# A change to a kernel

A Trainium2 kernel in Tile for eight cores. Each change is traced through the code before it is run; then its result is given, and at the end why.

## The inputs

From the reference program:

~~~python
D_MODEL = 1024
BATCH = 1
SEQ = 256
DEPTH = 2
CHUNK = 64
QBLK = 128
N_ATTN_HEADS = 8
ATTN_HEAD_DIM = 64
N_IDX_HEADS = 8
IDX_HEAD_DIM = 64
TOPK_MAX = 256
N_GLA_HEADS = 4
GLA_HEAD_K = 64
GLA_HEAD_V = 128
GLA_GATE_RANK = 16
GLA_GATE_TAU = 16.0
D_FF = 2816
PLE_DIM = 256
EPS = 1e-6
ATTN_W = N_ATTN_HEADS * ATTN_HEAD_DIM
IDX_Q_W = N_IDX_HEADS * IDX_HEAD_DIM
GLA_K_W = N_GLA_HEADS * GLA_HEAD_K
GLA_V_W = N_GLA_HEADS * GLA_HEAD_V
SPLIT_SIZES = (ATTN_W, ATTN_W, ATTN_W, IDX_Q_W, IDX_HEAD_DIM, N_IDX_HEADS,
               GLA_K_W, GLA_K_W, GLA_V_W, GLA_V_W, GLA_GATE_RANK, D_MODEL, D_MODEL)
W_IN = 5720
kernel_name = "hybrid_dsa_gla_macaron_ple"
_drawn_inputs = setup_float32
def setup_float32(seed: int = 0) -> dict:
    key = jax.random.key(0)
    ks = jax.random.split(key, 24)
    nrm = lambda k, shape, fan: jax.random.normal(k, shape, jnp.float32) * (fan ** -0.5)
    gain = lambda k, shape: 1.0 + 0.01 * jax.random.normal(k, shape, jnp.float32)
    L = DEPTH
    return {
        "x": jax.random.normal(ks[0], (BATCH, SEQ, D_MODEL), jnp.float32),
        "p": jax.random.normal(ks[1], (DEPTH, BATCH, SEQ, PLE_DIM), jnp.float32),
        "w_in": nrm(ks[2], (L, D_MODEL, W_IN), D_MODEL),
        "gla_gate_w2": nrm(ks[3], (L, GLA_GATE_RANK, GLA_K_W), GLA_GATE_RANK),
        "gla_gate_b": 0.1 * jax.random.normal(ks[4], (L, GLA_K_W), jnp.float32),
        "gla_norm": gain(ks[5], (L, GLA_HEAD_V)),
        "w_branch_a": nrm(ks[6], (L, ATTN_W, D_MODEL), ATTN_W),
        "w_branch_b": nrm(ks[7], (L, GLA_V_W, D_MODEL), GLA_V_W),
        "w_out": nrm(ks[8], (L, D_MODEL, D_MODEL), D_MODEL),
        "norm_ff1": gain(ks[9], (L, D_MODEL)),
        "norm_mix": gain(ks[10], (L, D_MODEL)),
        "norm_ff2": gain(ks[11], (L, D_MODEL)),
        "norm_ple": gain(ks[12], (L, D_MODEL)),
        "ff1_w_gate": nrm(ks[13], (L, D_MODEL, D_FF), D_MODEL),
        "ff1_w_up": nrm(ks[14], (L, D_MODEL, D_FF), D_MODEL),
        "ff1_w_down": nrm(ks[15], (L, D_FF, D_MODEL), D_FF),
        "ff2_w_gate": nrm(ks[16], (L, D_MODEL, D_FF), D_MODEL),
        "ff2_w_up": nrm(ks[17], (L, D_MODEL, D_FF), D_MODEL),
        "ff2_w_down": nrm(ks[18], (L, D_FF, D_MODEL), D_FF),
        "ple_w_proj": nrm(ks[19], (L, PLE_DIM, D_MODEL), PLE_DIM),
        "ple_w_gate": nrm(ks[20], (L, D_MODEL, D_MODEL), D_MODEL),
        "norm_final": gain(ks[21], (D_MODEL,)),
    }
def setup_float32(seed=0):
    import zlib
    import numpy as np
    out = dict(_drawn_inputs(seed))
    spreads = {}
    factors = {'gla_gate_b': 3.043,
     'gla_norm': 8.0,
     'norm_ff1': 4.909,
     'norm_mix': 3.511,
     'norm_ff2': 8.0,
     'norm_ple': 8.0,
     'norm_final': 5.49}
    for name, (base, spread) in spreads.items():
        noise = np.random.default_rng([zlib.crc32(name.encode()), seed]).standard_normal(out[name].shape)
        drawn = base * np.exp(spread * noise) if base else spread * noise
        out[name] = __import__('jax').numpy.asarray(drawn.astype(out[name].dtype))
    for name, factor in factors.items():
        out[name] = (out[name] * factor).astype(out[name].dtype)
    return out
def setup_inputs():
    return {k: jnp.asarray(v).astype(jnp.bfloat16) for k, v in setup_float32(0).items()}
~~~

## The kernel

This version passes the check below. Parts that the changes do not touch are left out, as marked.

~~~python
import ml_dtypes
import numpy as np
import concourse.bass as bass
from concourse import mybir
# ... lines 5 to 10 stand in the diff
G = [list(range(8))]
ALL = ("core_a", "core_b", "hbm")
L, S, D, R8, NR = 2, 256, 1024, 8, 32
FT = D // 128
DFF = 352
KT = ((0, 128), (128, 128), (256, 96))
EPS = 1e-6
NEG = -1.0e30
INADM = -2.0e30
# ... lines 20 to 38 left out
def _tables():
# ... lines 40 to 48 left out
    causal2 = np.concatenate([causal, causal], 1)
    f16 = np.concatenate(u, 1).astype(np.float16)
    sel = np.zeros((128, 32), np.float32)
    sel[np.arange(128), np.arange(128) % 32] = 1
    bmask = np.zeros((128, 16), np.float32)
    for p in range(128):
        bmask[p, 2 * (p // 32)] = 1
        bmask[p, 8 + 2 * (p // 32) + 1] = 1
    f32 = np.concatenate([causal2, sel, bmask], 1).astype(np.float32)
# ... lines 58 to 60 left out
    return f16, f32, adm
def kernel(tc, ins, outs):
    nc = tc.nc
    out = outs[0]
    pid = nc.sync.partition_id()
    t16, t32, tadm = _tables()
    d_id = nc.inline_tensor(np.eye(128, dtype=np.float16), "c_id16")
    d_idb = nc.inline_tensor(np.eye(128).astype(ml_dtypes.bfloat16), "c_idb")
    d16 = nc.inline_tensor(t16, "c_f16")
# ... lines 70 to 76 stand in the diff
            return ap.tile(shape, dt, name=name, tag=name, **({"bufs": bufs} if bufs else {}))
        idb = cp.tile([128, 128], BF, name="idb")
        nc.sync.dma_start(out=idb[:], in_=d_idb[:, :])
        xrow = cp.tile([32, D], BF, name="xrow")
        nc.sync.dma_start(out=xrow[:], in_=ins["x"][0, :, :])
        NV = 4 * L + 1
        grow = cp.tile([NV * 8, 128], BF, name="grow")
        for j, nm in enumerate(("norm_ff1", "norm_mix", "norm_ff2", "norm_ple")):
            nc.scalar.dma_start(out=grow[j * L * 8:(j + 1) * L * 8, :],
                                in_=ins[nm][:, :].rearrange("l (k p) -> (l k) p", p=128))
        nc.scalar.dma_start(out=grow[4 * L * 8:NV * 8, :], in_=ins["norm_final"][:].rearrange("(k p) -> k p", p=128))
        Wt = {}
        queue = []
        def want(key, shape, bufs, parts):
            def alloc():
                if key not in Wt:
                    Wt[key] = wp.tile(shape, BF, name=key[0] + "_t", tag=key[0] if key[0] not in ("g1", "g2") else "g", bufs=bufs)
                return Wt[key]
            for cost, fn in parts:
                queue.append((cost, key, alloc, fn))
        def pump(anchor, us):
            while queue and us > 0:
                cost, _, alloc, fn = queue.pop(0)
                last[0] = anchor
                us -= cost
                t = alloc()
                for d in fn(t):
                    if anchor is not None:
                        tc.add_manual_dep(d.ins, anchor.ins.name, mybir.DependencyInfo(
                            mybir.DependencyClass.Sync, mybir.DependencyReason.DATA), reason="pace")
        last = [None]
        def W(key):
            while any(q[1] == key for q in queue):
                pump(last[0], 0.01)
# ... lines 111 to 113 left out
        def ff_gu(l, f):
            def half(nm, off, k0):
                def fn(t):
                    return [nc.sync.dma_start(out=t[:, k0:k0 + 4, off:off + DFF],
                                              in_=kp(ins[f"{f}_w_{nm}"][l, :, :])[:, k0:k0 + 4, :])]
                return fn
            want(("gu", l, f), [128, 8, 2 * DFF], 3,
                 [(1.1, half("gate", 0, 0)), (1.1, half("gate", 0, 4)), (1.1, half("up", DFF, 0)), (1.1, half("up", DFF, 4))])
        def ff_dn(l, f):
            src = ins[f"{f}_w_down"]
            want(("dn", l, f), [128, 3, D], 2, [
                (1.5, lambda t: [nc.sync.dma_start(out=t[:, 0:2, :], in_=src[l, 0:256, :].rearrange("(k p) f -> p k f", p=128))]),
# ... lines 126 to 133 left out
        def mix_own(l):
            w = ins["w_in"]
            def cols(off, n, at, mul=None):
                m = n if mul is None else mul
                def fn(t):
                    return [nc.sync.dma_start(out=t[:, :, at:at + n], in_=kp(w[l, :, bass.ds(off, n)]))]
# ... lines 140 to 142 left out
            want(("win", l), [128, 8, 784], 2, [
# ... lines 144 to 149 left out
        def mix_out(l):
            want(("wbr", l), [128, 8, 128], 2, [(1.5, lambda t: [
                nc.sync.dma_start(out=t[0:64, :, :], in_=ins["w_branch_a"][l, :, :].rearrange("(r p) f -> p r f", p=64)),
                nc.sync.dma_start(out=t[64:128, :, :], in_=ins["w_branch_b"][l, :, :].rearrange("(r p) f -> p r f", p=64))])])
            want(("wo", l), [128, D], 2, [(0.8, lambda t: [nc.sync.dma_start(out=t[:], in_=ins["w_out"][l, :, :])])])
        def ple(l):
            want(("pw", l), [128, 2, D], 1, [(1.5, lambda t: [
                nc.sync.dma_start(out=t[:], in_=kp(ins["ple_w_proj"][l, :, :]))])])
            want(("pg", l), [128, 8, D], 1, [
                (1.5, (lambda k: lambda t: [nc.sync.dma_start(out=t[:, k:k + 2, :], in_=kp(ins["ple_w_gate"][l, :, :])[:, k:k + 2, :])])(k))
                for k in (0, 2, 4, 6)])
        for l in range(L):
            ff_gu(l, "ff1")
            ff_dn(l, "ff1")
# ... lines 164 to 166 left out
            ff_gu(l, "ff2")
            ff_dn(l, "ff2")
            ple(l)
        pump(None, 4.3)
        id16 = cp.tile([128, 128], FP, name="id16")
        nc.sync.dma_start(out=id16[:], in_=d_id[:, :])
        pump(None, 2.0)
        prow = cp.tile([32, L, 256], BF, name="prow")
        nc.sync.dma_start(out=prow[:], in_=ins["p"][:, 0, :, :].rearrange("l r f -> r l f"))
        nrow = cp.tile([32, 128], BF, name="nrow")
        nc.vector.memset(nrow[:], 0.0)
        nc.sync.dma_start(out=nrow[0:L, 64:128], in_=ins["gla_norm"][:, :])
        w2 = cp.tile([33, L, 64], BF, name="w2")
        nc.vector.memset(w2[:], 0.0)
        nc.sync.dma_start(out=w2[0:16, :, :], in_=ins["gla_gate_w2"][:, :, :].rearrange("l k f -> k l f"))
        nc.sync.dma_start(out=w2[32:33, :, :], in_=ins["gla_gate_b"][:, :].rearrange("(o l) f -> o l f", o=1))
        c16 = cp.tile([128, 2, 512], FP, name="c16")
        c32 = cp.tile([128, 304], F32, name="c32")
        adm = cp.tile([32, 256], F32, name="adm")
# ... lines 186 to 206 stand in the diff
        nc.vector.tensor_copy(gains[:].rearrange("p a b -> p (a b)"), gp[:, 0:NV * 8])
# ... lines 208 to 295 stand in the diff
                nc.vector.scalar_tensor_tensor(wsel[:, 8 * j:8 * j + 8], piw[:, 0:8], 512.0 ** -0.5, bmask[:, 8 * j:8 * j + 8],
                                               OP.mult, OP.mult, accum_out=iwv[:, j:j + 1])
# ... lines 298 to 315 stand in the diff
                m8 = T([32, 8], F32, "m8")
                nc.vector.max(m8[:], wk[:])
# ... lines 318 to 389 stand in the diff
            nc.gpsimd.tensor_tensor(qo[H], q2[:, :, 64:128], E[H, :, 320:384], OP.mult)
            nc.gpsimd.tensor_tensor(ko[H], k2[:, :, 0:64], E[H, :, 256:320], OP.mult)
            nc.gpsimd.tensor_tensor(qs[H], q2[:, 1, :], E[H, 1, 384:512], OP.mult)
            pks = pp.tile([128, 1024], FP, name="pks", tag="ps")
# ... lines 394 to 412 stand in the diff
            nc.tensor.matmul(po[:, 128:256], qs[H, :], st[H], start=False, stop=True)
            os_ = T([128, 2, 128], F32, "os")
            nc.scalar.copy(os_[:], po[:, 0:256].rearrange("p (a b) -> p a b", a=2))
            ssq = T([128, 2], F32, "ssq")
# ... lines 417 to 492 stand in the diff
        nc.vector.tensor_copy(gnT[:], npn[:, 0:32])
        ppp = pp.tile([128, 1024], BF, name="ppp", tag="ps")
        for l in range(L):
            for k in range(2):
# ... lines 497 to 504 stand in the diff
                    nc.tensor.matmul(ppe[:, ft * NR:(ft + 1) * NR], pw[:, k, ft * 128:(ft + 1) * 128], pT[:, 2 * l + k, :],
# ... lines 506 to 547 stand in the diff
~~~

## The check

Each version is built for the chip and then run in the instruction-level simulator with its race detector on. The run must end, and the outputs must be finite and agree with the reference within bounds. A version can fail by a data race, a semaphore race, a deadlock, NaN or inf, wrong values, a read of memory that it has not written, or a refusal by the build. The simulator fills memory that was never written with NaN and refuses most reads of bytes that still belong to an earlier tile. Tile gives a tile its slot at its first write; tiles of one tag take their slots in the order in which the code first writes them, while other ready work may be reordered; a deadlock over slots is found when the kernel is built. The race detector takes semaphore waits and drains, with what follows from them, as order. Queue order serves between TensorE's matmuls and transposes, except in the row-tile case below; on another engine it does not order a compute instruction's write after an earlier compute instruction's read, whatever the distance. It also counts as data races, when nothing orders them, two engines on one PSUM bank and 32-partition quadrant, reads included; two matmuls from different row tiles of one tiling mode into one bank and quadrant; and two Pool instructions in which different Q7 cores both read or both write the same 16 partitions, the cores being counted from each operand's start partition. A wait on an engine's compute instruction covers its earlier compute instructions. Most reads of SBUF or PSUM bytes last written under another tensor's name are refused, padding included.

## Change 1, to the kernel above

~~~diff
--- before.py
+++ after.py
@@ -5,6 +5,7 @@
 BF = mybir.dt.bfloat16
 FP = mybir.dt.float16
 F32 = mybir.dt.float32
+I32 = mybir.dt.int32
 AF = mybir.ActivationFunctionType
 OP = mybir.AluOpType
 AX = mybir.AxisListType
@@ -70,7 +71,7 @@
     d32 = nc.inline_tensor(t32, "c_f32")
     dadm = nc.inline_tensor(tadm, "c_adm")
     with tc.sbuf_pool(name="const", bufs=1) as cp, tc.sbuf_pool(name="wts", bufs=2) as wp, \
-            tc.sbuf_pool(name="act", bufs=1) as ap, tc.psum_pool(name="ps", bufs=8) as pp:
+            tc.sbuf_pool(name="act", bufs=1) as ap, tc.psum_pool(name="ps", bufs=7) as pp, tc.psum_pool(name="wps", bufs=1) as wpp:
         def ps(name):
             return pp.tile([128, 512], F32, name=name, tag="ps")
         def T(shape, dt, name, bufs=None):
@@ -186,21 +187,17 @@
         nc.sync.dma_start(out=c16[:], in_=d16[:, :].rearrange("p (b f) -> p b f", b=2))
         nc.sync.dma_start(out=c32[:], in_=d32[:, :])
         nc.sync.dma_start(out=adm[:], in_=dadm[bass.ds(pid, 1), :, :].rearrange("o p f -> (o p) f"))
-        causal2, sel, bmask = c32[:, 0:256], c32[:, 256:288], c32[:, 288:304]
+        causal2, bmask = c32[:, 0:256], c32[:, 288:304]
+        sel16 = cp.tile([128, 32], FP, name="sel16")
+        nc.vector.tensor_copy(sel16[:], c32[:, 256:288])
+        idf = cp.tile([128, 128], F32, name="idf")
+        nc.vector.tensor_copy(idf[:], id16[:])
+        epst = cp.tile([128, 1], F32, name="epst")
+        nc.vector.memset(epst[:], EPS)
+        pwarm = wpp.tile([128, 512], F32, name="pwarm")
+        nc.scalar.preload_act_table_set("natural_log_exp_and_others")
         onesm = cp.tile([128, 128], BF, name="onesm")
         nc.vector.memset(onesm[:], 1.0 / D)
-        mhalf = cp.tile([128, NR], F32, name="mhalf")
-        nc.vector.memset(mhalf[:], -0.5)
-        def ag(dst, src, pat="R p f -> S p R f"):
-            with tc.collective(replica_groups=G, shared_outs=[dst], sems=1) as cc:
-                (recv,) = cc.sems
-                inc = cc.remote_dma_broadcast_einops(dst, src, remote_sem=recv, repeat=pat)
-                cc.wait_inc(recv, inc, acquire=[dst])
-        def a2a(dst, src):
-            with tc.collective(replica_groups=G, shared_outs=[dst], sems=1) as cc:
-                (recv,) = cc.sems
-                inc = cc.remote_dma_broadcast_einops(dst, src, remote_sem=recv, rearrange="R p S f -> S p R f")
-                cc.wait_inc(recv, inc, acquire=[dst])
         gp = pp.tile([128, 512], BF, name="gp", tag="ps")
         nc.tensor.transpose(gp[:, 0:NV * 8], grow[:], idb[0:NV * 8, 0:NV * 8])
         gains = cp.tile([128, NV, 8], F32, name="gains")
@@ -208,88 +205,146 @@
         xp = pp.tile([128, 512], BF, name="xp", tag="ps")
         for k in range(FT):
             nc.tensor.transpose(xp[:, k * NR:(k + 1) * NR], xrow[:, k * 128:(k + 1) * 128], idb[0:32, 0:32])
-        x = T([128, FT, NR], F32, "x", 3)
-        nc.vector.tensor_copy(x[:].rearrange("p k r -> p (k r)"), xp[:, 0:256])
-        def norm(x_, gi, name, dt=FP):
-            sq = T([128, FT, NR], BF, "sq")
-            nc.scalar.activation(sq[:], x_[:], AF.Square)
-            xg = T([128, FT, NR], F32, "xg")
-            nc.vector.tensor_tensor(xg[:], x_[:], gains[:, gi, :].unsqueeze(2).to_broadcast([128, FT, NR]), OP.mult)
+        x0 = []
+        for j in range(2):
+            t = T([128, 128], F32, f"x{j}", 2)
+            nc.vector.tensor_copy(t[:], xp[:, 128 * j:128 * j + 128])
+            x0.append(t)
+        XT = [128, 4, NR]
+        def flat(t):
+            return t[:].rearrange("p a b -> p (a b)")
+        def warm(n):
+            for _ in range(n):
+                nc.tensor.matmul(pwarm[:], id16[:], c16[:, 0, :], start=True, stop=True)
+        def norm(xs, gi, name, dt=FP):
             ss = ps("ss")
+            sqs, xgs = [], []
+            for j in range(2):
+                sq = T(XT, BF, f"sq{j}")
+                nc.scalar.activation(flat(sq), xs[j], AF.Square)
+                xg = T(XT, F32, f"xg{j}")
+                nc.vector.tensor_tensor(xg[:], xs[j].rearrange("p (a b) -> p a b", b=NR),
+                                        gains[:, gi, 4 * j:4 * j + 4].unsqueeze(2).to_broadcast(XT), OP.mult)
+                sqs.append(sq)
+                xgs.append(xg)
             for k in range(FT):
-                nc.tensor.matmul(ss[:, 0:NR], onesm[:], sq[:, k, :], start=(k == 0), stop=(k == FT - 1))
+                nc.tensor.matmul(ss[:, 0:NR], onesm[:], sqs[k // 4][:, k % 4, :], start=(k == 0), stop=(k == FT - 1))
+            ln = T([128, NR], F32, "ln")
+            nc.scalar.activation(ln[:], ss[:, 0:NR], AF.Ln, bias=epst[:, 0:1])
             rs = T([128, NR], F32, "rs")
-            nc.vector.tensor_scalar(rs[:], ss[:, 0:NR], EPS, None, OP.add)
-            nc.gpsimd.tensor_tensor(rs[:], rs[:], mhalf[:], OP.pow)
-            h = T([128, FT, NR], dt, name)
-            nc.vector.tensor_tensor(h[:], xg[:], rs[:].unsqueeze(1).to_broadcast([128, FT, NR]), OP.mult)
-            return h
-        def gather_h(h):
-            hT = T([128, R8, FT, NR], FP, "hT", 2)
-            ag(hT[:].rearrange("p a b c -> p a (b c)"), h[:].rearrange("p b c -> p (b c)"))
+            nc.scalar.activation(rs[:], ln[:], AF.Exp, scale=-0.5)
+            hs = []
+            for j in range(2):
+                h = T(XT, dt, f"{name}{j}")
+                nc.vector.tensor_tensor(h[:], xgs[j][:], rs[:].unsqueeze(1).to_broadcast(XT), OP.mult)
+                hs.append(h)
+            return hs
+        def keep(ys):
+            xn = []
+            for j in range(2):
+                t = T([128, 128], F32, f"x{j}", 2)
+                nc.vector.tensor_copy(t[:], ys[j])
+                xn.append(t)
+            return xn
+        def gather_h(hs, n=2):
+            hT = [T([128, R8, 4, NR], FP, f"hT{j}", 1) for j in range(2)]
+            dst = [t[:].rearrange("p a b c -> p a (b c)") for t in hT]
+            with tc.collective(replica_groups=G, shared_outs=dst, sems=2) as cc:
+                incs = [cc.remote_dma_broadcast_einops(dst[j], flat(hs[j]), remote_sem=cc.sems[j], repeat="R p f -> S p R f")
+                        for j in range(2)]
+                for j in range(2):
+                    cc.wait_inc(cc.sems[j], incs[j], acquire=[dst[j]])
             return hT
-        def reduce_rows(src, x_):
-            dst = T([128, R8, FT * NR], FP, "red", 2)
-            a2a(dst[:], src[:].rearrange("p s a b -> p s (a b)"))
-            y = ps("ysum")
-            for r in range(R8):
-                nc.tensor.matmul(y[:, 0:256], id16[:], dst[:, r, :], start=(r == 0), stop=(r == R8 - 1))
-            xn = T([128, FT, NR], F32, "x", 3)
-            a = nc.vector.tensor_tensor(xn[:].rearrange("p k r -> p (k r)"), x_[:].rearrange("p k r -> p (k r)"), y[:, 0:256], OP.add)
-            return xn, a
-        def evac(dst, pst, b, scale):
-            o = dst[:, :, 2 * b:2 * b + 2, :].rearrange("p s k r -> p k s r")
-            i = pst[:].rearrange("p (k s r) -> p k s r", k=2, s=R8)
-            for k in range(2):
-                if k == 0:
+        def reduce_rows(emit, xs):
+            dst = [T([128, R8, 128], FP, f"red{j}", 1) for j in range(2)]
+            srcs = [emit(0), emit(1)]
+            with tc.collective(replica_groups=G, shared_outs=[d[:] for d in dst], sems=2) as cc:
+                incs = [cc.remote_dma_broadcast_einops(dst[j][:], srcs[j][:].rearrange("p s a b -> p s (a b)"),
+                                                       remote_sem=cc.sems[j], rearrange="R p S f -> S p R f") for j in range(2)]
+                for j in range(2):
+                    cc.wait_inc(cc.sems[j], incs[j], acquire=[dst[j][:]])
+            ys = []
+            for j in range(2):
+                y = ps("ysum")
+                nc.tensor.matmul(y[:, 0:128], idf[:], xs[j][:], start=True, stop=False)
+                ys.append(y)
+            warm(5)
+            for j in range(2):
+                for r in range(R8):
+                    a = nc.tensor.matmul(ys[j][:, 0:128], id16[:], dst[j][:, r, :], start=False, stop=(r == R8 - 1))
+            return [y[:, 0:128] for y in ys], a
+        def evac(dst, pst, f0, nf, scale, eng):
+            o = dst[:, :, f0:f0 + nf, :].rearrange("p s k r -> p k s r")
+            i = pst[:, 0:nf * 256].rearrange("p (k s r) -> p k s r", k=nf, s=R8)
+            for k in range(nf):
+                if eng == "act":
                     nc.scalar.activation(o[:, k], i[:, k], AF.Copy, scale=scale)
                 else:
                     nc.vector.tensor_scalar(o[:, k], i[:, k], scale, None, OP.mult)
+        def partial(j, mm, scale):
+            src = T([128, R8, 4, NR], FP, f"asrc{j}")
+            groups = ((0, 2, "act"), (2, 2, "dve")) if j == 0 else ((0, 2, "act"), (2, 1, "dve"), (3, 1, "act"))
+            for f0, nf, eng in groups:
+                pst = ps("pd")
+                for kk in range(nf):
+                    mm(pst[:, kk * 256:(kk + 1) * 256], 4 * j + f0 + kk)
+                evac(src, pst, f0, nf, scale, eng)
+            return src
         def v3(t, n=256):
             return t[:, 0:n].rearrange("p (a b) -> p a b", b=NR)
-        def ffn(l, f, h, x_, pump_us):
+        def ffn(l, f, hs, ys, pump_us):
             gu = W(("gu", l, f))
-            hT = gather_h(h)
+            hT = gather_h(hs)
+            xs = keep(ys) if ys is not None else x0
+            nc.scalar.preload_act_table_set("silu_and_others")
+            warm(8)
             aT = T([128, 3, S], FP, "aT")
             anchor = None
             for c, (c0, cn) in enumerate(KT):
-                pg, pu = ps("pg"), ps("pu")
-                for pst, off in ((pg, 0), (pu, DFF)):
-                    for k in range(FT):
-                        i = nc.tensor.matmul(v3(pst)[0:cn], gu[:, k, off + c0:off + c0 + cn], hT[:, :, k, :],
+                pp2 = [ps("pg"), ps("pu")]
+                order = [(0, 0), (1, 0), (0, 1), (1, 1)] if c == 0 else [(0, 0), (0, 1), (1, 0), (1, 1)]
+                for w_, half in order:
+                    off = w_ * DFF + c0
+                    for k in range(4 * half, 4 * half + 4):
+                        i = nc.tensor.matmul(v3(pp2[w_])[0:cn], gu[:, k, off:off + cn], hT[k // 4][:, :, k % 4, :],
                                              start=(k == 0), stop=(k == FT - 1))
                         if anchor is None:
                             anchor = i
                             pump(anchor, pump_us)
-                sg = T([128, S], F32, "sg")
-                nc.scalar.activation(sg[0:cn, :], pg[0:cn, 0:256], AF.Silu)
-                nc.vector.scalar_tensor_tensor(aT[0:cn, c, :], pu[0:cn, 0:256], 1.0 / 16, sg[0:cn, :], OP.mult, OP.mult)
+                sg = T([128, S], F32, "sg", 2)
+                nc.scalar.activation(sg[0:cn, :], pp2[0][0:cn, 0:256], AF.Silu)
+                nc.vector.scalar_tensor_tensor(aT[0:cn, c, :], pp2[1][0:cn, 0:256], 1.0 / 16, sg[0:cn, :], OP.mult, OP.mult)
+            nc.scalar.preload_act_table_set("natural_log_exp_and_others")
             dn = W(("dn", l, f))
-            src = T([128, R8, FT, NR], FP, "asrc")
-            for b in range(4):
-                pst = ps("pd")
-                for kk in range(2):
-                    ft = 2 * b + kk
-                    for c, (c0, cn) in enumerate(KT):
-                        nc.tensor.matmul(pst[:, kk * 256:(kk + 1) * 256], dn[0:cn, c, ft * 128:(ft + 1) * 128], aT[0:cn, c, :],
-                                         start=(c == 0), stop=(c == 2))
-                evac(src, pst, b, 8.0)
-            return reduce_rows(src, x_)
-        def mixer(l, h, x_):
+            def mm(o, ft):
+                for c, (c0, cn) in enumerate(KT):
+                    nc.tensor.matmul(o, dn[0:cn, c, ft * 128:(ft + 1) * 128], aT[0:cn, c, :], start=(c == 0), stop=(c == 2))
+            return reduce_rows(lambda j: partial(j, mm, 8.0), xs)
+        H = slice(64, 128)
+        def mixer(l, hs, ys):
             wik, wiq, win = (W((n, l)) for n in ("wik", "wiq", "win"))
-            hT = gather_h(h)
+            h = lambda k: hs[k // 4][:, k % 4, :]
+            hT = [T([128, R8, 4, NR], FP, f"hT{j}", 1) for j in range(2)]
+            hTk = lambda k: hT[k // 4][:, :, k % 4, :]
+            ik = T([128, R8, NR], F32, "ik")
+            ikl = T([128, NR], F32, "ikl")
+            dst = [t[:].rearrange("p a b c -> p a (b c)") for t in hT] + [ik[:]]
             pik = ps("pik")
             for k in range(FT):
-                nc.tensor.matmul(pik[:, 0:NR], wik[:, k, 0:128], h[:, k, :], start=(k == 0), stop=(k == FT - 1))
-            ikl = T([128, NR], F32, "ikl")
+                nc.tensor.matmul(pik[:, 0:NR], wik[:, k, 0:128], h(k), start=(k == 0), stop=(k == FT - 1))
             nc.scalar.copy(ikl[:], pik[:, 0:NR])
-            ik = T([128, R8, NR], F32, "ik")
-            ag(ik[:], ikl[:])
-            h4 = T([128, FT, 4, NR], FP, "h4")
-            nc.gpsimd.tensor_copy(h4[:], h[:].unsqueeze(2).to_broadcast([128, FT, 4, NR]))
+            with tc.collective(replica_groups=G, shared_outs=dst, sems=3) as cc:
+                srcs = [flat(hs[0]), flat(hs[1]), ikl[:]]
+                incs = [cc.remote_dma_broadcast_einops(dst[j], srcs[j], remote_sem=cc.sems[j], repeat="R p f -> S p R f")
+                        for j in range(3)]
+                for j in range(3):
+                    cc.wait_inc(cc.sems[j], incs[j], acquire=[dst[j]])
+            xs = keep(ys)
             piw = ps("piw")
             for k in range(FT):
-                nc.tensor.matmul(piw[:, 0:8], h4[:, k].rearrange("p a b -> p (a b)"), wik[:, k, 128:136], start=(k == 0), stop=(k == FT - 1))
+                for j in range(4):
+                    nc.tensor.matmul(piw[32 * j:32 * j + 32, 0:8], h(k), wik[:, k, 128:136], start=(k == 0), stop=(k == FT - 1),
+                                     tile_position=(0, 32 * j), skip_group_check=True)
             wsel = T([128, 16], F32, "wsel")
             iwv = T([128, 2], F32, "iwv")
             for j in range(2):
@@ -298,18 +353,44 @@
             piq = ps("piq")
             for pr in range(4):
                 for k in range(FT):
-                    nc.tensor.matmul(piq[:, pr * NR:(pr + 1) * NR], wiq[:, k, pr * 128:(pr + 1) * 128], h[:, k, :],
+                    nc.tensor.matmul(piq[:, pr * NR:(pr + 1) * NR], wiq[:, k, pr * 128:(pr + 1) * 128], h(k),
                                      start=(k == 0), stop=(k == FT - 1))
             iq = T([128, 128], F32, "iq")
             nc.scalar.copy(iq[:], piq[:, 0:128])
-            rl = T([128, 2, 256], F32, "rl")
-            pI = ps("pI")
+            warm(3)
+            hR = T([128, FT, R8, NR], FP, "hR", 1)
+            for j in range(2):
+                nc.vector.tensor_copy(hR[:, 4 * j:4 * j + 4], hT[j][:].rearrange("p a b c -> p b a c"))
+            pga, pq0, pq1 = ps("pga"), ps("pq"), ps("pq")
+            def proj(pst, c0, n, ks):
+                for k in ks:
+                    i = nc.tensor.matmul(v3(pst)[0:n], win[:, k, c0:c0 + n], hTk(k), start=(k == 0), stop=(k == FT - 1))
+                return i
+            i = proj(pga, 768, 16, range(4))
+            pump(i, 9.0)
+            proj(pq0, 0, 128, range(4))
+            proj(pga, 768, 16, range(4, 8))
+            gaT = T([33, S], FP, "gaT")
+            nc.gpsimd.memset(gaT[:], 0.0)
+            nc.gpsimd.memset(gaT[32:33, :], 1.0)
+            nc.scalar.copy(gaT[0:16, :], pga[0:16, 0:256])
+            pscs = []
             for j in range(2):
                 psc = ps("psc")
                 nc.tensor.matmul(psc[:, 0:256], iq[64 * j:64 * j + 64, :], ik[64 * j:64 * j + 64].rearrange("p a b -> p (a b)"),
                                  start=True, stop=True)
-                nc.vector.tensor_scalar(rl[:, j, :], psc[:, 0:256], 0.0, iwv[:, j:j + 1], OP.max, OP.mult)
-                nc.tensor.matmul(pI[0:32, 0:256], sel, rl[:, j, :], start=(j == 0), stop=(j == 1))
+                pscs.append(psc)
+            rl = T([128, 2, 256], FP, "rl")
+            for j in range(2):
+                nc.vector.tensor_scalar(rl[:, j, :], pscs[j][:, 0:256], 0.0, iwv[:, j:j + 1], OP.max, OP.mult)
+            proj(pq0, 0, 128, range(4, 8))
+            pG = ps("pG")
+            for b in range(2):
+                nc.tensor.matmul(pG[:, b * 64:(b + 1) * 64], gaT[:, b * 128:(b + 1) * 128], w2[:, l, :], start=True, stop=True)
+            pI = ps("pI")
+            for j in range(2):
+                nc.tensor.matmul(pI[0:32, 0:256], sel16[:], rl[:, j, :], start=(j == 0), stop=(j == 1))
+            proj(pq1, 128, 128, range(8))
             wk = T([32, 256], F32, "wk")
             nc.vector.tensor_tensor(wk[:], pI[0:32, 0:256], adm[:], OP.add)
             for it in range(8):
@@ -318,72 +399,37 @@
                 nc.vector.match_replace(wk[:], m8[:], wk[:], NEG)
             msk = T([32, 256], BF, "msk")
             nc.vector.tensor_scalar(msk[:], wk[:], NEG, NEG, OP.not_equal, OP.mult)
-            mall = T([32, R8, 256], BF, "mall")
-            ag(mall[:], msk[:])
-            pga = ps("pga")
-            for k in range(FT):
-                i = nc.tensor.matmul(v3(pga)[0:16], win[:, k, 768:784], hT[:, :, k, :], start=(k == 0), stop=(k == FT - 1))
-                if k == 0:
-                    pump(i, 9.0)
-            gaT = T([33, S], FP, "gaT")
-            nc.gpsimd.memset(gaT[:], 0.0)
-            nc.gpsimd.memset(gaT[32:33, :], 1.0)
-            nc.scalar.copy(gaT[0:16, :], pga[0:16, 0:256])
-            qk = []
-            for j, sc in ((0, 0.125), (1, 1.0)):
-                pq = ps("pq")
+            nls = T([128, 2, 64], FP, "nls")
+            ab = T([128, 128], F32, "ab")
+            rg = T([128, 128], F32, "rg")
+            nc.scalar.activation(ab[:], pG[:, 0:128], AF.Abs)
+            nc.scalar.activation(rg[:], pG[:, 0:128], AF.Relu, scale=-1.0)
+            nc.scalar.activation(ab[:], ab[:], AF.Exp, scale=-1.0)
+            nc.scalar.activation(ab[:], ab[:], AF.Ln, bias=1.0)
+            nc.gpsimd.tensor_tensor(flat(nls), rg[:], ab[:], OP.add)
+            qT = T([128, S], FP, "qT")
+            kT = T([128, S], FP, "kT")
+            nc.scalar.activation(qT[:], pq0[:, 0:256], AF.Copy, scale=0.125)
+            nc.scalar.copy(kT[:], pq1[:, 0:256])
+            E = T([128, 2, 512], F32, "E")
+            pEs = []
+            for b in range(2):
+                pE = ps("pE")
+                nc.tensor.matmul(pE[64:128, :], nls[:, b, :], c16[:, b, :], start=True, stop=True)
+                nc.scalar.activation(E[64:128, b, :], pE[64:128, :], AF.Exp, scale=-1.0 / 16)
+            prw = ps("prw")
+            for b in range(2):
                 for k in range(FT):
-                    nc.tensor.matmul(v3(pq), win[:, k, 128 * j:128 * j + 128], hT[:, :, k, :], start=(k == 0), stop=(k == FT - 1))
-                t = T([128, S], FP, f"qk{j}")
-                nc.scalar.activation(t[:], pq[:, 0:256], AF.Copy, scale=sc)
-                qk.append(t)
-            qT, kT = qk
-            hR = T([128, FT, R8, NR], FP, "hR", 1)
-            nc.vector.tensor_copy(hR[:], hT[:].rearrange("p a b c -> p b a c"))
-            prw = ps("prw")
-            for b in range(2):
-                for k in range(FT):
-                    nc.tensor.matmul(prw[:, b * 256:(b + 1) * 256], hR[:, k, 4 * b:4 * b + 4, :].rearrange("p a b -> p (a b)"), win[:, k, 256:512],
-                                     start=(k == 0), stop=(k == FT - 1))
+                    nc.tensor.matmul(prw[:, b * 256:(b + 1) * 256], hR[:, k, 4 * b:4 * b + 4, :].rearrange("p a b -> p (a b)"),
+                                     win[:, k, 256:512], start=(k == 0), stop=(k == FT - 1))
             prv = prw[:].rearrange("p (b f) -> p b f", b=2)
             v = T([128, 2, 192], FP, "v")
             nc.scalar.copy(v[:], prv[:, :, 0:192])
-            gr = T([128, 2, 64], F32, "gr")
-            nc.scalar.copy(gr[:], prv[:, :, 192:256])
-            pm = ps("pm")
-            for j in range(2):
-                for k in range(FT):
-                    nc.tensor.matmul(v3(pm[:, j * 256:(j + 1) * 256]), win[:, k, 512 + 128 * j:640 + 128 * j], hT[:, :, k, :],
-                                     start=(k == 0), stop=(k == FT - 1))
-            mgs = T([128, 2, S], F32, "mgs")
-            nc.scalar.copy(mgs[:], pm[:].rearrange("p (b f) -> p b f", b=2))
-            pG = ps("pG")
-            for b in range(2):
-                nc.tensor.matmul(pG[:, b * 64:(b + 1) * 64], gaT[:, b * 128:(b + 1) * 128], w2[:, l, :], start=True, stop=True)
-            ab = T([128, 128], F32, "ab")
-            nc.scalar.activation(ab[:], pG[:, 0:128], AF.Abs)
-            rg = T([128, 128], F32, "rg")
-            nc.scalar.activation(rg[:], pG[:, 0:128], AF.Relu, scale=-1.0)
-            eg = T([128, 128], F32, "eg")
-            nc.scalar.activation(eg[:], ab[:], AF.Exp, scale=-1.0)
-            lg = T([128, 128], F32, "lg")
-            nc.scalar.activation(lg[:], eg[:], AF.Ln, bias=1.0)
-            nls = T([128, 2, 64], FP, "nls")
-            nc.gpsimd.tensor_tensor(nls[:].rearrange("p a b -> p (a b)"), rg[:], lg[:], OP.add)
-            E = T([128, 2, 512], F32, "E")
-            for b in range(2):
-                pE = ps("pE")
-                nc.tensor.matmul(pE[64:128, :], nls[:, b, :], c16[:, b, :], start=True, stop=True)
-                nc.scalar.activation(E[64:128, b, :], pE[64:128, :], AF.Exp, scale=-1.0 / 16)
-            H = slice(64, 128)
             q2 = qT[H, :].rearrange("p (b t) -> p b t", b=2)
             k2 = kT[H, :].rearrange("p (b t) -> p b t", b=2)
-            qe = T([128, 2, 128], F32, "qe")
-            ke = T([128, 2, 128], F32, "ke")
-            qo = T([128, 2, 64], FP, "qo")
-            ko = T([128, 2, 64], FP, "ko")
-            qs = T([128, 128], FP, "qs")
-            ks = T([128, 128], FP, "ks")
+            qe, ke = T([128, 2, 128], F32, "qe"), T([128, 2, 128], F32, "ke")
+            qo, ko = T([128, 2, 64], FP, "qo"), T([128, 2, 64], FP, "ko")
+            qs, ks = T([128, 128], FP, "qs"), T([128, 128], FP, "ks")
             nc.gpsimd.tensor_tensor(ks[H], k2[:, 0, :], E[H, 0, 384:512], OP.mult)
             nc.gpsimd.tensor_tensor(qe[H], q2, E[H, :, 0:128], OP.mult)
             nc.gpsimd.tensor_tensor(ke[H], k2, E[H, :, 128:256], OP.mult)
@@ -394,19 +440,39 @@
             nc.tensor.transpose(pks[:, 0:64], ks[H, :], id16[H, 64:128])
             ksT = T([128, 64], FP, "ksT")
             nc.scalar.copy(ksT[:], pks[:, 0:64])
-            pA = ps("pA")
-            for b in range(2):
-                nc.tensor.matmul(pA[:, b * 128:(b + 1) * 128], ke[H, b, :], qe[H, b, :], start=True, stop=True)
-            pO = ps("pO")
-            for b in range(2):
-                nc.tensor.matmul(pO[0:64, b * 64:(b + 1) * 64], ko[H, b, :], qo[H, b, :], start=True, stop=True)
             pS = ps("pS")
             nc.tensor.matmul(pS[64:128, 0:128], ksT[:], v[:, 0, 64:192], start=True, stop=True)
             st = T([128, 128], FP, "st")
             nc.scalar.copy(st[H], pS[H, 0:128])
+            pm = ps("pm")
+            for j in range(2):
+                for k in range(FT):
+                    nc.tensor.matmul(v3(pm[:, j * 256:(j + 1) * 256]), win[:, k, 512 + 128 * j:640 + 128 * j], hTk(k),
+                                     start=(k == 0), stop=(k == FT - 1))
+            pA = ps("pA")
+            for b in range(2):
+                nc.tensor.matmul(pA[:, b * 128:(b + 1) * 128], ke[H, b, :], qe[H, b, :], start=True, stop=True)
+            pO = ps("pO")
+            for b in range(2):
+                nc.tensor.matmul(pO[0:64, b * 64:(b + 1) * 64], ko[H, b, :], qo[H, b, :], start=True, stop=True)
+            As = T([128, 256], F32, "As")
+            nc.scalar.copy(As[:], pA[:, 0:256])
             AT = T([128, 2, 128], FP, "AT")
-            nc.vector.tensor_tensor(AT[:].rearrange("p a b -> p (a b)"), pA[:, 0:256], causal2, OP.mult)
+            nc.gpsimd.tensor_tensor(flat(AT), As[:], causal2, OP.mult)
+            lx = T([128, 640], F32, "lx")
+            lr = T([128, 640], F32, "lr")
+            gr = T([128, 2, 64], F32, "gr")
+            nc.scalar.copy(gr[:], prv[:, :, 192:256])
+            grs = prv[:, :, 192:256]
+            lx3 = lx[:, 0:128].rearrange("p (b f) -> p b f", b=2)
+            lr3 = lr[:, 0:128].rearrange("p (b f) -> p b f", b=2)
+            nc.scalar.activation(lx3, gr[:], AF.Abs)
+            nc.scalar.activation(lx[:, 128:640], pm[:], AF.Abs)
             nc.scalar.copy(AT[0:64, :, 64:128], pO[0:64, 0:128].rearrange("p (a b) -> p a b", a=2))
+            nc.scalar.activation(lx[:], lx[:], AF.Exp, scale=-1.0)
+            nc.scalar.activation(lx[:], lx[:], AF.Ln, bias=1.0)
+            nc.scalar.activation(lr3, gr[:], AF.Relu, scale=-1.0)
+            nc.scalar.activation(lr[:, 128:640], pm[:], AF.Relu, scale=-1.0)
             po = ps("po")
             nc.tensor.matmul(po[:, 0:128], AT[:, 0, :], v[:, 0, 64:192], start=True, stop=True)
             nc.tensor.matmul(po[:, 128:256], AT[:, 1, :], v[:, 1, 64:192], start=True, stop=False)
@@ -417,76 +483,86 @@
             junk = T([128, 128], F32, "junk")
             for b in range(2):
                 nc.scalar.activation(junk[:], os_[:, b, :], AF.Square, scale=128.0 ** -0.5, accum_out=ssq[:, b:b + 1])
-            rst2 = T([128, 2], F32, "rst2")
-            nc.gpsimd.tensor_scalar(ssq[:], ssq[:], EPS, None, OP.add)
-            nc.gpsimd.tensor_tensor(rst2[:], ssq[:], mhalf[:, 0:2], OP.pow)
-            ge = T([128, 2, 64], F32, "ge")
-            nc.scalar.activation(ge[:], gr[:], AF.Exp, scale=-1.0)
-            nc.gpsimd.tensor_scalar(ge[:], ge[:], 1.0, None, OP.add)
+            nc.gpsimd.tensor_tensor(lr[:], lr[:], lx[:], OP.add)
+            sg = T([128, 640], F32, "sgm")
+            nc.scalar.activation(ssq[:], ssq[:], AF.Ln, bias=epst[:, 0:1])
+            rst = T([128, 2], F32, "rst")
+            nc.scalar.activation(rst[:], ssq[:], AF.Exp, scale=-0.5)
+            nc.scalar.activation(sg[:], lr[:], AF.Exp, scale=-1.0)
             sgr = T([128, 2, 64], F32, "sgr")
-            nc.vector.reciprocal(ge[:], ge[:])
-            nc.gpsimd.tensor_tensor(sgr[:], gr[:], ge[:], OP.mult)
+            nc.gpsimd.tensor_tensor(flat(sgr), flat(gr), sg[:, 0:128], OP.mult)
+            warm(6)
+            mall = T([32, R8, 256], BF, "mall")
+            with tc.collective(replica_groups=G, shared_outs=[mall[:]], sems=1, stream="m") as cc:
+                inc = cc.remote_dma_broadcast_einops(mall[:], msk[:], remote_sem=cc.sems[0], repeat="R p f -> S p R f")
+                cc.wait_inc(cc.sems[0], inc, acquire=[mall[:]])
             ob = T([128, 2, 64], FP, "ob")
             for b in range(2):
-                nc.vector.scalar_tensor_tensor(ob[:, b, :], os_[:, b, 0:64], rst2[:, b:b + 1], sgr[:, b, :], OP.mult, OP.mult)
+                nc.vector.scalar_tensor_tensor(ob[:, b, :], os_[:, b, 0:64], rst[:, b:b + 1], sgr[:, b, :], OP.mult, OP.mult)
+            pbt = pp.tile([128, 1024], FP, name="pbt", tag="ps")
+            for b in range(2):
+                nc.tensor.transpose(pbt[64:128, b * 128:(b + 1) * 128], ob[:, b, :], id16[:])
             osrc = T([128, S], FP, "osrc")
-            pbt = pp.tile([128, 1024], FP, name="pbt", tag="ps")
-            for b in range(2):
-                nc.tensor.transpose(pbt[64:128, b * 128:(b + 1) * 128], ob[:, b, :], id16[:])
             nc.scalar.activation(osrc[H, :], pbt[H, 0:256], AF.Copy, scale=gnT[H, l:l + 1])
-            pls = [ps("pl0"), ps("pl1")]
-            blk = ((0, 128), (128, 256))
-            for b, (o, n) in enumerate(blk):
-                pl = pls[b][:, 0:n]
-                for r in range(4):
-                    nc.tensor.matmul(pls[b][32 * r:32 * r + 32, 0:n], idb[0:32, 0:32], mall[:, 4 * b + r, 0:n],
-                                     start=True, stop=False, tile_position=(0, 32 * r), skip_group_check=True)
-                nc.tensor.matmul(pl, qT[0:64, b * 128:(b + 1) * 128], kT[0:64, 0:n], start=False, stop=True, skip_group_check=True)
-            nmx = T([128, 2], F32, "nmx")
-            P = T([128, 384], FP, "P")
-            sm = T([128, 2], F32, "sm")
-            rsm = T([128, 2], F32, "rsm")
-            Dg = T([128, 2, 128], FP, "Dg")
-            for b, (o, n) in enumerate(blk):
-                nc.vector.tensor_reduce(nmx[:, b:b + 1], pls[b][:, 0:n], AX.X, OP.max, negate=True)
-                nc.scalar.activation(P[:, o:o + n], pls[b][:, 0:n], AF.Exp, bias=nmx[:, b:b + 1], accum_out=sm[:, b:b + 1])
-                nc.vector.reciprocal(rsm[:, b:b + 1], sm[:, b:b + 1])
-                nc.vector.tensor_scalar(Dg[:, b, :], id16[:], rsm[:, b:b + 1], None, OP.mult)
-            ppt = ps("ppt")
-            for j, b in ((0, 0), (1, 1), (2, 1)):
-                nc.tensor.matmul(ppt[:, j * 128:(j + 1) * 128], P[:, j * 128:(j + 1) * 128], Dg[:, b, :], start=True, stop=True)
-            PT = T([128, 384], FP, "PT")
-            nc.scalar.copy(PT[:, 0:128], ppt[:, 0:128])
-            nc.vector.tensor_copy(PT[:, 128:384], ppt[:, 128:384])
-            pov = ps("pov")
-            nc.tensor.matmul(pov[0:64, 0:128], v[:, 0, 0:64], PT[:, 0:128], start=True, stop=True)
-            nc.tensor.matmul(pov[0:64, 128:256], v[:, 0, 0:64], PT[:, 128:256], start=True, stop=False)
-            nc.tensor.matmul(pov[0:64, 128:256], v[:, 1, 0:64], PT[:, 256:384], start=False, stop=True)
-            nc.vector.tensor_copy(osrc[0:64, :], pov[0:64, 0:256])
+            oasrc = T([64, S], FP, "oasrc")
             oall = T([128, R8, S], FP, "oall")
-            ag(oall[:], osrc[:])
-            tg = T([128, 2, S], F32, "tg")
-            nc.scalar.activation(tg[:], mgs[:], AF.Tanh, scale=0.5)
+            oaall = T([64, R8, S], FP, "oaall")
             wbr, wo = W(("wbr", l)), W(("wo", l))
+            with tc.collective(replica_groups=G, shared_outs=[oall[H], oaall[:]], sems=2, stream="o") as cc:
+                inc0 = cc.remote_dma_broadcast_einops(oall[H], osrc[H], remote_sem=cc.sems[0], repeat="R p f -> S p R f")
+                cc.wait_inc(cc.sems[0], inc0, acquire=[oall[H]])
+                pls = [ps("pl0"), ps("pl1")]
+                blk = ((0, 128), (128, 256))
+                for b, (o, n) in enumerate(blk):
+                    pl = pls[b][:, 0:n]
+                    for r in range(4):
+                        i = nc.tensor.matmul(pls[b][32 * r:32 * r + 32, 0:n], idb[0:32, 0:32], mall[:, 4 * b + r, 0:n],
+                                             start=True, stop=False, tile_position=(0, 32 * r), skip_group_check=True)
+                        if b == 0 and r == 0:
+                            pump(i, 3.0)
+                    nc.tensor.matmul(pl, qT[0:64, b * 128:(b + 1) * 128], kT[0:64, 0:n], start=False, stop=True, skip_group_check=True)
+                nmx = T([128, 2], F32, "nmx")
+                P = T([128, 384], FP, "P")
+                sm = T([128, 2], F32, "sm")
+                rsm = T([128, 2], F32, "rsm")
+                Dg = T([128, 2, 128], FP, "Dg")
+                for b, (o, n) in enumerate(blk):
+                    nc.vector.tensor_reduce(nmx[:, b:b + 1], pls[b][:, 0:n], AX.X, OP.max, negate=True)
+                for b, (o, n) in enumerate(blk):
+                    nc.scalar.activation(P[:, o:o + n], pls[b][:, 0:n], AF.Exp, bias=nmx[:, b:b + 1], accum_out=sm[:, b:b + 1])
+                    nc.vector.reciprocal(rsm[:, b:b + 1], sm[:, b:b + 1])
+                    nc.vector.tensor_scalar(Dg[:, b, :], id16[:], rsm[:, b:b + 1], None, OP.mult)
+                ppt0, ppt1 = ps("ppt0"), ps("ppt1")
+                PT = T([128, 384], FP, "PT")
+                nc.tensor.matmul(ppt0[:, 0:128], P[:, 0:128], Dg[:, 0, :], start=True, stop=True)
+                nc.scalar.copy(PT[:, 0:128], ppt0[:, 0:128])
+                for j in range(2):
+                    nc.tensor.matmul(ppt1[:, j * 128:(j + 1) * 128], P[:, (j + 1) * 128:(j + 2) * 128], Dg[:, 1, :], start=True, stop=True)
+                nc.vector.tensor_copy(PT[:, 128:384], ppt1[:, 0:256])
+                pov0, pov1 = ps("pov0"), ps("pov1")
+                nc.tensor.matmul(pov0[0:64, 0:128], v[:, 0, 0:64], PT[:, 0:128], start=True, stop=True)
+                nc.scalar.copy(oasrc[:, 0:128], pov0[0:64, 0:128])
+                nc.tensor.matmul(pov1[0:64, 0:128], v[:, 0, 0:64], PT[:, 128:256], start=True, stop=False)
+                nc.tensor.matmul(pov1[0:64, 0:128], v[:, 1, 0:64], PT[:, 256:384], start=False, stop=True)
+                nc.vector.tensor_copy(oasrc[:, 128:256], pov1[0:64, 0:128])
+                inc1 = cc.remote_dma_broadcast_einops(oaall[:], oasrc[:], remote_sem=cc.sems[1], repeat="R p f -> S p R f")
+                cc.wait_inc(cc.sems[1], inc1, acquire=[oaall[:]])
             pya, pyb = ps("pya"), ps("pyb")
+            m1 = T([128, 2, S], F32, "m1")
             for r in range(R8):
-                i = nc.tensor.matmul(pya[:, 0:256], wbr[0:64, r, :], oall[0:64, r, :], start=(r == 0), stop=(r == R8 - 1))
-                nc.tensor.matmul(pyb[:, 0:256], wbr[H, r, :], oall[H, r, :], start=(r == 0), stop=(r == R8 - 1))
+                i = nc.tensor.matmul(pyb[:, 0:256], wbr[H, r, :], oall[H, r, :], start=(r == 0), stop=(r == R8 - 1))
+            nc.vector.tensor_tensor(m1[:, 1, :], sg[:, 384:640], pyb[:, 0:256], OP.mult)
+            warm(6)
+            for r in range(R8):
+                i = nc.tensor.matmul(pya[:, 0:256], wbr[0:64, r, :], oaall[:, r, :], start=(r == 0), stop=(r == R8 - 1))
                 if r == 0:
-                    pump(i, 2.5)
-            m1 = T([128, 2, S], F32, "m1")
-            nc.vector.scalar_tensor_tensor(m1[:, 0, :], tg[:, 0, :], 1.0, pya[:, 0:256], OP.add, OP.mult)
-            nc.vector.scalar_tensor_tensor(m1[:, 1, :], tg[:, 1, :], 1.0, pyb[:, 0:256], OP.add, OP.mult)
+                    pump(i, 2.0)
+            nc.vector.tensor_tensor(m1[:, 0, :], sg[:, 128:384], pya[:, 0:256], OP.mult)
             mg = T([128, S], FP, "mg")
             nc.vector.tensor_tensor(mg[:], m1[:, 0, :], m1[:, 1, :], OP.add)
-            src = T([128, R8, FT, NR], FP, "asrc")
-            for b in range(4):
-                pst = ps("pd")
-                for kk in range(2):
-                    ft = 2 * b + kk
-                    nc.tensor.matmul(pst[:, kk * 256:(kk + 1) * 256], wo[:, ft * 128:(ft + 1) * 128], mg[:], start=True, stop=True)
-                evac(src, pst, b, 0.5)
-            return reduce_rows(src, x_)
+            def mm(o, ft):
+                nc.tensor.matmul(o, wo[:, ft * 128:(ft + 1) * 128], mg[:], start=True, stop=True)
+            return reduce_rows(lambda j: partial(j, mm, 1.0), xs)
         npn = pp.tile([128, 1024], BF, name="npn", tag="ps")
         nc.tensor.transpose(npn[:, 0:32], nrow[:], idb[0:32, 0:32])
         gnT = cp.tile([128, 32], F32, name="gnT")
@@ -497,8 +573,10 @@
                 nc.tensor.transpose(ppp[:, (2 * l + k) * NR:(2 * l + k + 1) * NR], prow[:, l, k * 128:(k + 1) * 128], idb[0:32, 0:32])
         pT = cp.tile([128, 2 * L, NR], BF, name="pT")
         nc.vector.tensor_copy(pT[:].rearrange("p a b -> p (a b)"), ppp[:, 0:2 * L * NR])
-        def ple_stage(l, x_):
+        def ple_stage(l, ys):
             pw, pgw = W(("pw", l)), W(("pg", l))
+            hs = norm(ys, 3 * L + l, "h")
+            nc.scalar.preload_act_table_set("silu_and_others")
             ppe = ps("ppe")
             for ft in range(FT):
                 for k in range(2):
@@ -506,42 +584,52 @@
                                      start=(k == 0), stop=(k == 1))
             pe = T([128, 256], F32, "pe")
             nc.scalar.activation(pe[:], ppe[:, 0:256], AF.Copy, scale=0.5)
-            h = norm(x_, 3 * L + l, "hp")
-            pgt = ps("pgt")
-            for ft in range(FT):
-                for k in range(FT):
-                    nc.tensor.matmul(pgt[:, ft * NR:(ft + 1) * NR], pgw[:, k, ft * 128:(ft + 1) * 128], h[:, k, :],
-                                     start=(k == 0), stop=(k == FT - 1))
-            th = T([128, 256], F32, "th")
-            nc.scalar.activation(th[:], pgt[:, 0:256], AF.Tanh, scale=0.5)
-            gp_ = T([128, 256], F32, "gpp")
-            nc.vector.scalar_tensor_tensor(gp_[:], th[:], 1.0, pe[:], OP.add, OP.mult)
-            xn = T([128, FT, NR], F32, "x", 3)
-            nc.vector.tensor_tensor(xn[:].rearrange("p k r -> p (k r)"), x_[:].rearrange("p k r -> p (k r)"), gp_[:], OP.add)
+            warm(4)
+            xn = []
+            for j in range(2):
+                pgt = ps("pgt")
+                for ft in range(4):
+                    for k in range(FT):
+                        nc.tensor.matmul(pgt[:, ft * NR:(ft + 1) * NR], pgw[:, k, (4 * j + ft) * 128:(4 * j + ft + 1) * 128],
+                                         hs[k // 4][:, k % 4, :], start=(k == 0), stop=(k == FT - 1))
+                th = T([128, 128], F32, f"th{j}")
+                nc.scalar.activation(th[:], pgt[:, 0:128], AF.Tanh, scale=0.5)
+                nc.vector.scalar_tensor_tensor(th[:], th[:], 1.0, pe[:, 128 * j:128 * j + 128], OP.add, OP.mult)
+                t = T([128, 128], F32, f"xn{j}")
+                a = nc.vector.tensor_tensor(t[:], ys[j], th[:], OP.add)
+                xn.append(t)
+            nc.scalar.preload_act_table_set("natural_log_exp_and_others")
             return xn
+        xs = x0
         for l in range(L):
-            h = norm(x, l, "h")
-            x, a = ffn(l, "ff1", h, x, 8.0)
-            pump(a, 2.0)
-            h = norm(x, L + l, "h")
-            x, a = mixer(l, h, x)
-            pump(a, 2.0)
-            h = norm(x, 2 * L + l, "h")
-            x, a = ffn(l, "ff2", h, x, 8.0)
+            hs = norm([t[:] for t in xs], l, "h")
+            x0 = xs
+            ys, a = ffn(l, "ff1", hs, None, 8.0)
+            pump(a, 1.5)
+            hs = norm(ys, L + l, "h")
+            ys, a = mixer(l, hs, ys)
+            pump(a, 1.5)
+            hs = norm(ys, 2 * L + l, "h")
+            ys, a = ffn(l, "ff2", hs, ys, 8.0)
             pump(a, 5.0)
-            x = ple_stage(l, x)
-        h = norm(x, 4 * L, "hfin", F32)
-        idf = cp.tile([128, 128], F32, name="idf")
-        nc.vector.tensor_copy(idf[:], id16[:])
+            xs = ple_stage(l, ys)
+        hs = norm([t[:] for t in xs], 4 * L, "hf", F32)
         orow = T([32, D], BF, "orow")
+        oall = wp.tile([32, R8, D], BF, name="ofin", tag="pg", bufs=1)
+        with tc.collective(replica_groups=G, shared_outs=[oall[:]], sems=2) as cc:
+            incs = []
+            for j in range(2):
+                pf = ps("pf")
+                for k in range(4):
+                    nc.tensor.transpose(pf[0:32, k * 128:(k + 1) * 128], hs[j][:, k, :], idf[:])
+                if j == 0:
+                    nc.scalar.copy(orow[:, 0:512], pf[0:32, :])
+                else:
+                    nc.vector.tensor_copy(orow[:, 512:1024], pf[0:32, :])
+            incs = [cc.remote_dma_broadcast_einops(oall[:, :, 512 * j:512 * j + 512], orow[:, 512 * j:512 * j + 512],
+                                                   remote_sem=cc.sems[j], repeat="R p f -> S p R f") for j in range(2)]
+            for j in range(2):
+                cc.wait_inc(cc.sems[j], incs[j], acquire=[oall[:, :, 512 * j:512 * j + 512]])
         for j in range(2):
-            pf = ps("pf")
-            for k in range(4):
-                nc.tensor.transpose(pf[0:32, k * 128:(k + 1) * 128], h[:, 4 * j + k, :], idf[:])
-            if j == 0:
-                nc.scalar.copy(orow[:, 0:512], pf[0:32, :])
-            else:
-                nc.vector.tensor_copy(orow[:, 512:1024], pf[0:32, :])
-        oall = wp.tile([32, R8, D], BF, name="ofin", tag="pg", bufs=1)
-        ag(oall[:], orow[:])
-        nc.sync.dma_start(out=out[0].rearrange("(a r) f -> r a f", r=32), in_=oall[:])
+            nc.sync.dma_start(out=out[0].rearrange("(a r) f -> r a f", r=32)[:, :, 512 * j:512 * j + 512],
+                              in_=oall[:, :, 512 * j:512 * j + 512])
~~~

### Trace

1. Hunks, in order.
 - `I32` is added and unused. PSUM tag "ps" goes from 8 to 7 bufs, and `wps` holds `pwarm`.
 - `sel16`, `epst` and table preloads are added and `idf` is moved up; `mhalf`, `ag`, `a2a` go.
 - x is split into x0/x1 halves. `norm` uses Ln/Exp. `ysum` stays in PSUM until `keep`. `gather_h` and `reduce_rows` use two semaphores; hT0/1 and red0/1 have one buffer.
 - `ffn` interleaves pg/pu.
 - Mixer: one three-output collective; `piw` by column tiles; `rl` in fp16; reordered projections; gates by softplus; `AT` made on Pool from `As`; streams "m" and "o"; `oall[H]` and `oaall`.
 - `ple_stage`, the main loop and the output gather are split in halves.

2. PSUM count: 7 + 1 = 8 banks of 2 KiB, which fits. Does seven deadlock? At the end of `reduce_rows`, two ysum are live; `norm` adds ss, and pik follows before `keep(ys)` reads both. In `ple_stage`: two ysum, ss, ppe and two pgt make six. In the mixer, first writes run pik, piw, piq, pga, pq0, psc, psc, and pG then takes pik's slot, whose reader `ikl` is earlier. pI and pq1 take slots freed by `wsel` and `iq`. Later prw, pks, pS, pm, pA, pO are six; po is the seventh. pbt needs pks, pS or pA, read by `ksT`, `st`, `As`. No cycle over slots shows.

3. Who writes `pwarm`? Only `warm`, 512 fp32 columns, and nobody reads it. All its writers are TensorE with full K = 128, in queue order. Closed.

4. `ysum`: is the fp32 seed kept? `matmul(y[:, 0:128], idf[:], xs[j][:], start=True, stop=False)` goes through the PE, and r = 0..7 follow with `start=False`, the last with stop. Between them `warm(5)` starts only in pwarm's bank, and each ysum has its own bank. The seed sets the written bits, so r = 0 adds. The value is x plus the sum, as before.

5. `piw`: at k = 0, j = 0..3 write partitions 0–31, 32–63, 64–95, 96–127 with start. The Trainium skill's PSUM page makes the zero region one bank by the quadrants written, so the four open groups do not clear each other. All share row tile 0. h(k) is [128,32], giving 32 output rows; this replaces h4's fourfold copy exactly.

6. Halves of x: at l = 0 `x0` holds tiles. `ffn(..., None)` takes `xs = ... else x0`, read when called, after `x0 = xs` in the loop. The mixer's keep uses slot 2 of each x tag and ff2's keep reuses slot 1, whose last reader is the ff1 seed matmul. At l = 1 the tiles are xn0/xn1. Shapes [128,128] rearrange to 4 × 32. Closed.

7. Arithmetic. rs = exp(-0.5·ln(ms + eps)) equals the power. The gates are exp(-(relu(-x) + ln(1 + exp(-|x|)))), the sigmoid; sg[:,0:128] is gr's, 128:384 pairs with pya and 384:640 with pyb. The old factor 0.5 on (tanh+1) becomes 1.0. `rl` in fp16 can move a near-tied top-k choice; each element's rounding is about 2^-11 relative, a modest risk.

8. `evac` and `partial`: j = 0 fills ft 0–1 and 2–3; j = 1 fills 4–5, 6 and 7, the latter two from separate banks. Each pd is read by one engine. All four k slots of each asrc are written. In `ffn`, c = 0 order pg first half, pu first half, pg second, pu second uses separate banks, start only at k = 0.

9. Operands: the new DVE ops take one PSUM input each (pyb, pya, ys). The new Pool ops take SBUF only: `As` is copied out of pA by ACT, and `lr`, `lx`, `sg` are SBUF. `oall[0:64]` is never written, but reads are `oall[H, r, :]` and `oaall[:, r, :]`, both in shared_outs and acquired. pyb matmuls use row tile 64, pya row tile 0, in different banks. oaall starts at partition 0, as does wbr[0:64].

10. Weights: per-layer pump total goes from 36.5 to 38. The second layer's pg cannot be reached before the first ple, since 32.0 of a layer's own list stands ahead of its pg and only about 17 carries over. `ofin` takes [32, 8·1024] BF, 16 KiB, the same as pg. The output halves are each 512 columns and are awaited.

11. Pool neighbours. The order on Pool is memset gaT[0:33], memset gaT[32:33], nls, ks[H], qe[H], ke[H], qo[H], ko[H], qs[H], AT, lr, sgr. The H operands start at partition 64, so cores 0–3 serve 64–127. nls and AT start at 0, so cores 4–7 serve 64–127. Is each switch ordered?
 - The two memsets overlap in gaT's row 32, so Tile tracks that pair as a WAW.
 - memset to nls: nls needs rg and ab from pG, which reads gaT. Ordered.
 - nls to ks[H]: ks needs E, from pE, which reads nls. Ordered.

12. qs[H] to AT: `nc.gpsimd.tensor_tensor(flat(AT), As[:], causal2, OP.mult)` shares no tile with qs, E, q2, qo or ko. Its chain is As, then pA, whose operands are `ke[H, b, :]` and `qe[H, b, :]`. A wait on ke covers ks, qe and ke only. PE's earlier waits reach ks through pks. pO, which waits for ko, comes after pA, and the matmul reading `qs[H, :]` comes after AT itself. So no semaphore on this chain covers qo, ko or qs.

13. Does Pool's queue close that? The Trainium skill's GPSIMD page says consecutive Pool instructions are not a barrier between Q7 cores: each core starts the next when its own share is done. Core 4 is idle during qs and can begin AT on partitions 64–79 while core 0 reads and writes there for qs. That is two Pool instructions with different cores both reading and both writing the same 16 partitions, which the check counts. In the old order the next Pool instruction was `nc.gpsimd.tensor_scalar(ssq[:], ...)`, which depended on os_, po and so on qs. That cover went when AT moved from VectorE to Pool.

14. lr and sgr share AT's core map. lr against qs has only ACT inputs, Ln and Relu, which follow `nc.scalar.copy(AT[0:64, ...])` in code. That waits for ko through pO, not qs. The same gap remains in principle.

15. Weighing. The bank count, the ysum seed and the renamed gathers close. The fp16 top-k is a small risk. Steps 12–13 leave a pair unordered on every schedule that keeps code order, unless the builder adds a wait of its own for different core maps, which no printed line shows. The forecast is a data race between `qs[H]` (with qo, ko) and the Pool write of AT in the first mixer.

Verdict before the run: it fails with a data race (chance of passing: 43 in 100).

### Result

The version passed the check.

## Why change 1 passed

A near version was refused by the build:

~~~text
ValueError: Not enough space for pool "act" with 82.28125 kb per partition, max_allocated=0 in MemoryType.SB. There was 80.15625 kb per partition left
Pool allocated at kernel.py:83
~~~

From that version to this one:

~~~diff
--- before.py
+++ after.py
@@ -248,5 +248,5 @@
             return xn
         def gather_h(hs, n=2):
-            hT = [T([128, R8, 4, NR], FP, f"hT{j}", 2) for j in range(2)]
+            hT = [T([128, R8, 4, NR], FP, f"hT{j}", 1) for j in range(2)]
             dst = [t[:].rearrange("p a b c -> p a (b c)") for t in hT]
             with tc.collective(replica_groups=G, shared_outs=dst, sems=2) as cc:
@@ -257,5 +257,5 @@
             return hT
         def reduce_rows(emit, xs):
-            dst = [T([128, R8, 128], FP, f"red{j}", 2) for j in range(2)]
+            dst = [T([128, R8, 128], FP, f"red{j}", 1) for j in range(2)]
             srcs = [emit(0), emit(1)]
             with tc.collective(replica_groups=G, shared_outs=[d[:] for d in dst], sems=2) as cc:
@@ -325,5 +325,5 @@
             wik, wiq, win = (W((n, l)) for n in ("wik", "wiq", "win"))
             h = lambda k: hs[k // 4][:, k % 4, :]
-            hT = [T([128, R8, 4, NR], FP, f"hT{j}", 2) for j in range(2)]
+            hT = [T([128, R8, 4, NR], FP, f"hT{j}", 1) for j in range(2)]
             hTk = lambda k: hT[k // 4][:, :, k % 4, :]
             ik = T([128, R8, NR], F32, "ik")
~~~

The tightest place is SBUF. The message says pool "act" wants 82.28125 kb per partition with 80.15625 left, so 2.125 too much. The differing lines only change the last argument of `T` from 2 to 1.

A tile `[128, R8, 4, NR]` in FP takes 8·4·32·2 = 2048 bytes per partition. `hT0` and `hT1` therefore save 4 KiB, and `red0` and `red1` save another 4. The pool falls to 74.28125, leaving 5.875. The third hunk uses the same `hT` tags, and a tag's slots are shared, so it adds no second saving. The deciding rule is the capacity in the message.

One buffer is also safe across cores. A peer can push the next gather only after `reduce_rows`, which needs this core's `asrc` halves, and these depend on its reads of `hT`. Likewise, `red` is pushed again only after a gather whose source comes from `norm(ys, ...)`, behind the matmuls that read `dst[j][:, r, :]`. `wait_inc` with `acquire=[dst[j]]` holds this core's later reads until the count arrives, although the call itself executes nothing.

The Pool pair `qs[H]` and `AT` was not reported. The run shows it passed the detector, but the printed lines do not name the edge.

On a chip. No chip run of this version is shown, and a pass in the simulator leaves that open.

The trace in hindsight. Steps 12 and 13 went wrong in turning an unproved order into a race. They followed `flat(AT), As[:], causal2` through `pA` and found no cover for `qs`. They then assumed that the scheduler adds no wait between Pool instructions with different core maps. Step 15 named that condition and still forecast against it. The core counting was right, and the hazard is real when nothing orders the pair. The run reported none, likely because of an edge not visible in the print.

Step 14 is false under the check's own rule. `nc.scalar.copy(AT[0:64, :, 64:128], ...)` overwrites part of the Pool's `AT`, so it waits for that instruction, and such a wait covers the earlier `qs`. The `lx` Exp and Ln that feed `lr` follow that copy in the code.

No step visited the single buffers of `hT` and `red`, neither their bytes nor their reuse by peers. Step 1 listed them and nothing followed. The shapes and the order of collectives were printed.

To carry over. When a change splits collective destinations and alters their buffer counts, add up the bytes per tag and check that each peer's next push depends on this core's last read. An order missing from the printed dataflow between two Pool instructions is a doubt rather than a race where the scheduler places the waits.
